# A change to a kernel

A Trainium2 kernel in raw Bass. Each change is traced through the code before it is run; then its result is given, and at the end why.

## The inputs

From the reference program:

~~~python
D_MODEL = 1024
BATCH = 1
SEQ = 256
DEPTH = 2
CHUNK = 64
PE_DIM = 256
EPS = 1e-6
M_HEADS = 4
M_DK = 256
M_DV = 256
M_QK = M_HEADS * M_DK
M_V = M_HEADS * M_DV
CONV_K = 4
R_HEADS = 4
R_DK = 256
R_DV = 512
R_QK = R_HEADS * R_DK
R_V = R_HEADS * R_DV
ROPE_BASE = 10000.0
D_FF = 4 * D_MODEL
IN_SIZES = (M_QK, M_QK, M_V, M_V, M_HEADS, M_HEADS, R_QK, R_QK, R_V, R_V, D_MODEL, D_MODEL)
N_IN = M_QK * 2 + M_V * 2 + M_HEADS * 2 + R_QK * 2 + R_V * 2 + D_MODEL * 2
F_GATE_OFFSET = M_QK * 2 + M_V * 2 + M_HEADS
GLA_HEADS = 4
GLA_VW = D_MODEL // 2
GLA_DV = GLA_VW // GLA_HEADS
GLA_KW = GLA_VW // 2
GLA_DK = GLA_KW // GLA_HEADS
GLA_LORA = 16
GLA_TAU = 16.0
GLA_CHUNK = 64
RWKV_W = D_MODEL - GLA_VW
RWKV_HEAD = 64
RWKV_HEADS = RWKV_W // RWKV_HEAD
RWKV_W_LORA = 32
RWKV_A_LORA = 32
RWKV_G_LORA = 96
RWKV_LNX_EPS = 64e-5
ATT_HEADS = 8
ATT_HEAD = D_MODEL // ATT_HEADS
IDX_HEADS = 8
IDX_DIM = 64
TOPK_MAX = 256
Q_BLOCK = 128
ROPE_THETA = 10000.0
NEG = -1e30
def setup_inputs(seed=0):
    out = dict(first_inputs(seed))
    for name, value in second_inputs(seed + 1).items():
        if name != "x":
            out[name + "_2"] = value
    return out
def setup_inputs(seed=0):
    import zlib
    import numpy as np
    out = dict(_drawn_inputs(seed))
    spreads = {}
    factors = {'conv_b': 5.812,
     'norm3_g': 3.933,
     'gla_a_b_2': 4.439,
     'gla_norm_g_2': 4.668,
     'rwkv_w2_2': 8.0,
     'rwkv_a0_2': 3.334,
     'rwkv_lnx_g_2': 2.856,
     'rwkv_lnx_b_2': 5.013}
    for name, (base, spread) in spreads.items():
        noise = np.random.default_rng([zlib.crc32(name.encode()), seed]).standard_normal(out[name].shape)
        drawn = base * np.exp(spread * noise) if base else spread * noise
        out[name] = __import__('jax').numpy.asarray(drawn.astype(out[name].dtype))
    for name, factor in factors.items():
        out[name] = (out[name] * factor).astype(out[name].dtype)
    return out
~~~

## The kernel

This version passes the check below. Parts that the changes do not touch are left out, as marked.

~~~python
from contextlib import ExitStack
import numpy as np
import concourse.bass as bass
from concourse import mybir
F32 = mybir.dt.float32
F32R = mybir.dt.float32r
U32 = mybir.dt.uint32
ALU = mybir.AluOpType
ACT = mybir.ActivationFunctionType
AXX = mybir.AxisListType.X
P = 128
D = 1024
S = 256
TT = S // P
KD = D // P
LAYERS = 2
CW = 512
KB = 4
TW = KB * CW
RAW = 4
SPLIT = 2
# ... lines 22 to 25 left out
NEG = 1e30
# ... lines 27 to 70 left out
CHUNK_T = 64
# ... lines 72 to 85 left out
EVEN, EVEN_OUT, ODD, ODD_OUT = 0, 12, 148, 156
PEER_Q, PEER_UV = (16, 160), (20, 164)
# ... lines 88 to 97 left out
JH = KEYS // 2
PAIRS = JH // 2
GT = 4
HOT = 3
GROUPS = S // GT
EXPERT_PAIRS = 2 * PAIRS
HELD = 48
EARLY = EXPERT_PAIRS - HELD
HELD_J = 2 * HELD
LATE_J = KEYS - HELD_J
SETS = 16
# ... lines 109 to 111 left out
TRIPLE = 21
# ... lines 113 to 125 left out
WEIGHED = [_p for _p in range(EXPERT_PAIRS) if TOKENS_BEFORE[_p]]
# ... lines 127 to 132 left out
def output_at(o):
    return HELD + o if o < EARLY else EXPERT_PAIRS + o
# ... lines 135 to 150 left out
CHUNK_B, TILE_B, READ_B = {}, {}, []
# ... lines 152 to 154 left out
        TILE_B[_name, _i] = _t + 2 * _i
        READ_B.append((_by, 1 + sum(b == _by for b, _ in READ_B)))
LO_BY_POOL = set(range(2, 25)) | set(range(27, HELD, 2))
# ... lines 158 to 169 left out
HALVES = tuple(slice(t * P, (t + 1) * P) for t in range(TT))
# ... lines 171 to 183 left out
CHUNKS = TT * CH
# ... lines 185 to 188 left out
ODD_PE = steps("it", "index0", "index1", "qt0", "qt1", "L00", "L10", "qt2", "qt3", "L01", "L11", "T00", "T01", "T10", "T11",
               "O00", "O10", "O01", "O11")
ODD_ACT = steps("it", "index0", "index1", "qt0", "qt1", "qt2", "qt3", "E00", "E01", "E10", "E11", "C00", "C01", "C10", "C11")
# ... lines 192 to 217 left out
        self.w_hi = sb("w_hi", [P, SPLIT, TW], F32R)
        self.w_lo = sb("w_lo", [P, SPLIT, TW], F32R)
        self.x = sb("x", [P, TT, D])
        self.lead = sb("lead", [P, LEAD])
        self.act_hi = sb("act_hi", [P, KD, S], F32R)
        self.act_lo = sb("act_lo", [P, KD, S], F32R)
        self.ident = self.lead[:, 0:P]
        self.small = self.lead[:, P:P + SMALL]
        self.const_lead = self.lead[:, P + SMALL:P + SMALL + CONSTS_B - CONST_LEAD]
        self.psum = [ctx.enter_context(nc.psum_tensor(f"bank{b}", [P, CW], F32)) for b in range(8)]
        self.raw_loaded = [sem(f"raw_loaded{r}") for r in range(RAW)]
        self.hi_ready = sem("hi_ready")
        self.lo_ready = sem("lo_ready")
        self.tile_used = sem("tile_used")
        self.x_ready = sem("x_ready")
        self.out_stored = sem("out_stored")
def first_block(nc, ctx, m, x_in, rows, cols, bgate, p_t, w_pe, final_row, identity, consts_a):
    raw, w_hi, w_lo, x, act_hi, act_lo, ident, psum = m.raw, m.w_hi, m.w_lo, m.x, m.act_hi, m.act_lo, m.ident, m.psum
    raw_loaded, hi_ready, lo_ready, tile_used, x_ready = m.raw_loaded, m.hi_ready, m.lo_ready, m.tile_used, m.x_ready
# ... lines 237 to 299 left out
    read_dve = sem("read_dve")
    std_ready = sem("std_ready")
    front_added = sem("front_added")
    half_done = sem("half_done")
# ... lines 304 to 345 left out
    with nc.Block() as block:
# ... lines 347 to 385 left out
        def _(pe):
# ... lines 387 to 399 left out
            def natural(base, k0, c, per, hi, lo, ready, tiles, half):
                for j in range(per) if tiles is None else tiles:
                    k = k0 + j
                    pe.wait_ge(hi_ready, base + (k + 1))
                    apart = half is not None and j == per - 1
# ... lines 405 to 476 left out
            def transposes(src, blocks, first=0):
                for b in range(first // 2, (first + blocks) // 2):
                    for k in (2 * b, 2 * b + 1):
                        for t in range(TT):
                            last = nc.tensor.transpose(psum[4 + b][:, (k % 2) * S + t * P:(k % 2) * S + (t + 1) * P],
                                                       src(k, t), ident)
                    last.then_inc(trans_done, 1)
            pe.wait_ge(ident_loaded, 16)
            for layer in range(LAYERS):
# ... lines 486 to 522 left out
                def normed(i):
                    for t in range(TT):
                        pe.wait_ge(xn_ready, TT * i + t + 1 + layer * A_LAYER["xn_ready"])
                        for k in range(KD):
                            last = nc.tensor.transpose(psum[4 + k // 2][:, (k % 2) * S + t * P:(k % 2) * S + (t + 1) * P],
                                                       gate[:, t, k * P:(k + 1) * P], ident)
                            if t == TT - 1 and k % 2:
                                last.then_inc(trans_done, 1)
# ... lines 531 to 566 left out
                def attend(h0, width, values, qk_ready, v_chunk, y_read, between, warmth=0):
# ... lines 568 to 577 left out
                    def scores(h):
                        if h >= 2:
                            pe.wait_ge(weighed_ready, h0 + h - 1 + layer * A_LAYER["weighed_ready"])
                        bank = psum[4 + h % 2]
# ... lines 582 to 662 left out
        def _(act):
            def split_hi(base, k, free=True):
                act.wait_ge(raw_loaded[k % RAW], base * (16 // RAW) + 16 * (k // RAW + 1))
                if free:
                    act.wait_ge(tile_used, base + (k - 1))
                nc.scalar.activation(w_hi[:, k % SPLIT, :], raw[:, k % RAW, :], ACT.Copy).then_inc(hi_ready, 1)
# ... lines 669 to 690 left out
            for layer in range(LAYERS):
# ... lines 692 to 695 left out
                def taken(name, i):
                    act.wait_ge(tile_used, base + (TILE[name, i] + PER_CHUNK[name]))
# ... lines 698 to 713 left out
                def mixed(first, k0, banks=range(KD // 2)):
                    for b in banks:
                        act.wait_ge(trans_done, first + b + 1 + layer * A_LAYER["trans_done"])
                        do(nc.scalar.activation(mix_hi[:, k0 + 2 * b:k0 + 2 * b + 2, :].rearrange("p k s -> p (k s)"),
                                                psum[4 + b][:, :], ACT.Copy), t_hi)
# ... lines 719 to 833 left out
                for half, (one, two) in enumerate((("ffa1", "ffa2"), ("ffb1", "ffb2"))):
                    for i in range(4):
# ... lines 836 to 843 left out
                        act.wait_ge(sq_ready, 4 * half + i + 1 + layer * A_LAYER["sq_ready"])
# ... lines 845 to 850 left out
                for i in range(2):
# ... lines 852 to 855 left out
                    for t in range(TT):
                        if i and t == 0:
                            act.wait_ge(half_done, 3 + layer * A_LAYER["half_done"])
# ... lines 859 to 867 left out
        def _(dve):
            def split_lo(base, k):
                dve.wait_ge(hi_ready, base + (k + 1))
                nc.vector.tensor_tensor(w_lo[:, k % SPLIT, :], raw[:, k % RAW, :], w_hi[:, k % SPLIT, :].bitcast(F32), ALU.subtract).then_inc(lo_ready, 1)
# ... lines 872 to 874 left out
            for layer in range(LAYERS):
# ... lines 876 to 879 left out
                def taken(name, i):
                    dve.wait_ge(tile_used, base + (TILE[name, i] + PER_CHUNK[name]))
# ... lines 882 to 885 left out
                def norm(i, name=None):
                    if i:
                        dve.wait_ge(half_done, i + layer * A_LAYER["half_done"])
# ... lines 889 to 911 left out
                def mixed(first, k0, banks=range(KD // 2)):
                    for b in banks:
                        dve.wait_ge(t_hi, first + b + 1 + layer * A_LAYER["t_hi"])
                        ks = slice(k0 + 2 * b, k0 + 2 * b + 2)
                        do(V.tensor_tensor(mix_lo[:, ks, :].rearrange("p k s -> p (k s)"), psum[4 + b][:, :],
                                           mix_hi[:, ks, :].rearrange("p k s -> p (k s)").bitcast(F32), ALU.subtract), t_lo)
# ... lines 918 to 1050 left out
                for i in range(2):
# ... lines 1052 to 1054 left out
                    for t in range(TT):
                        cs = slice(i * CW, (i + 1) * CW)
# ... lines 1057 to 1113 left out
                for i in range(2):
# ... lines 1115 to 1119 left out
                    for t in range(TT):
                        cs = slice(i * CW, (i + 1) * CW)
# ... lines 1122 to 1125 left out
                def add(name, i, t, signal):
                    cs = slice(i * CW, (i + 1) * CW)
                    do(V.tensor_tensor(x[:, t, cs], x[:, t, cs], psum[2 * (CHUNK[name, i] % 2) + t][:, :], ALU.add), signal)
                def residual(name, i):
                    taken(name, i)
                    for t in range(TT):
                        add(name, i, t, read_dve if t else None)
                stream("out", 0)
                residual("out", 0)
                dve.sem_inc(front_added, 1)
# ... lines 1136 to 1138 left out
                for half, (one, two) in enumerate((("ffa1", "ffa2"), ("ffb1", "ffb2"))):
                    for i in range(4):
# ... lines 1141 to 1143 left out
                        dve.wait_ge(ff_hi, 4 * half + i + 1 + layer * A_LAYER["ff_hi"])
                        do(V.tensor_tensor(mix_lo[:, 4 * i:4 * i + 4, :], conv[:, :, :], mix_hi[:, 4 * i:4 * i + 4, :].bitcast(F32), ALU.subtract), ff_lo)
                    for i in range(2):
                        last = half and i
                        stream(two, i, left=3 if last else 0)
                        if half:
                            r = row_of(two, i)
                            for t in range(TT):
                                cs = slice(i * CW, (i + 1) * CW)
# ... lines 1153 to 1157 left out
                        if half and i == 0:
                            dve.sem_inc(front_added, 1)
                norm(2, "ffb2")
                split_lo(base, TILE["peg", 0] + 1)
                for i in range(2):
# ... lines 1163 to 1165 left out
                    for t in range(TT):
                        dve.wait_ge(gated, 10 + TT * i + t + 1 + layer * A_LAYER["gated"])
                        cs = slice(i * CW, (i + 1) * CW)
# ... lines 1169 to 1171 left out
                    if i == 0:
                        dve.sem_inc(front_added, 1)
            dve.wait_ge(final_loaded, 16)
            for t in range(TT):
                dve.wait_ge(std_ready, TT * 3 * LAYERS + t + 1)
# ... lines 1177 to 1180 left out
def second_block(nc, ctx, m, base, erows, ecols, lora_w, side_w, keys, ln_rows, consts_b, spill, out):
    raw, w_hi, w_lo, x, act_hi, act_lo, ident, psum = m.raw, m.w_hi, m.w_lo, m.x, m.act_hi, m.act_lo, m.ident, m.psum
    raw_loaded, hi_ready, lo_ready, tile_used = m.raw_loaded, m.hi_ready, m.lo_ready, m.tile_used
    V, A = nc.vector, nc.scalar
# ... lines 1185 to 1191 left out
    small, const_lead = m.small, m.const_lead
# ... lines 1193 to 1317 left out
    c_hi = sb("c_hi", [P, 2, 2 * S], F32R, summing)
    c_lo = sb("c_lo", [P, 2, 2 * S], F32R, summing)
# ... lines 1320 to 1327 left out
    ln_rows_at = (ln_row_mix, ln_row_ffn, ln_row_mix, ln_row_ffn)
    buffer = {}
    before = {}
    holder = {}
    for _k in range(total):
        places = [_k - base - uv for uv in PEER_UV if 0 <= _k - base - uv < TRIPLE]
        buffer[_k] = places[0] % 3 if places else _k % SPLIT
        before[_k] = holder.get(buffer[_k])
        holder[buffer[_k]] = _k
    def hi_of(k):
        return w_hi3[:, :] if buffer[k] == SPLIT else w_hi[:, buffer[k], :]
    def lo_of(k):
        return w_lo3[:, :] if buffer[k] == SPLIT else w_lo[:, buffer[k], :]
# ... lines 1341 to 1348 left out
    x_ready = m.x_ready
# ... lines 1350 to 1352 left out
    half_done = sem("b_half_done")
    side_hi_ready, side_lo_ready = sem("side_hi_ready"), sem("side_lo_ready")
    read_act, read_dve = sem("b_read_act"), sem("b_read_dve")
# ... lines 1356 to 1377 left out
    c_hi_ready, c_lo_ready = sem("c_hi_ready"), sem("c_lo_ready")
    out_stored = m.out_stored
    def normed(n, t):
        return TT + TT * n + t + 1
    def wait_read(eng, c):
        by, count = READ_B[c]
        eng.wait_ge(read_act if by == "act" else read_dve, count)
    def wait_lo(eng, k):
        by_pool, count = LO_COUNT[k - base] if k >= base else (False, k + 1)
        eng.wait_ge(lo_pool if by_pool else lo_ready, count)
    block = ctx.enter_context(nc.Block())
    @block.sync
    def _(sp):
        def stream(first, end, source):
            for k in range(first, end):
                wait_lo(sp, k - RAW)
                sp.dma_start(raw[:, k % RAW, :], m.weights[source + k - first]).then_inc(raw_loaded[k % RAW], 16)
        at = base + RAW
        for layer in range(LAYERS):
            first = base + PEER_UV[layer]
            stream(at, first, at)
            for q in range(2 * EXPERT_PAIRS):
                k = first + q
                stream(k, k + 1, first + expert_at(q)[2])
                for s in range(SETS):
                    if q == PAIR_OF[SET_GROUPS * s + SET_GROUPS - 1] + RAW + 1:
                        sp.wait_ge(gates_read, GROUPS * layer + SET_GROUPS * (s + 1))
                        sp.dma_start(spill[s], staged[:, s % 2, :, :].rearrange("p j t -> p (j t)")).then_inc(spilled[s % 2], 16)
                    if q == output_at(s) + RAW:
                        if s == 0:
                            for b in range(2):
                                sp.wait_ge(spilled[b], 16 * (SETS // 2) * (layer + 1))
                        sp.wait_ge(c_lo_ready, EXPERT_PAIRS * layer + s + 1)
                        sp.dma_start(pairs_of(s, 1).rearrange("p j s -> p (j s)"), spill[s]).then_inc(reloaded, 16)
# ... lines 1412 to 1420 stand in the diff
        pool.dma_start(const_even[:, :], consts_b[:, 0:CONST_EVEN]).then_inc(b_const, 16)
        pool.dma_start(const_rest[:, :], consts_b[:, CONST_EVEN:CONST_LEAD]).then_inc(b_const, 16)
# ... lines 1423 to 1426 left out
        def ln_load(n):
            pool.dma_start(ln_rows_at[n][:, 0, :], ln_rows[2 * n].partition_broadcast(P)).then_inc(ln_loaded, 16)
            pool.dma_start(ln_rows_at[n][:, 1, :], ln_rows[2 * n + 1].partition_broadcast(P)).then_inc(ln_loaded, 16)
        def lo(k):
            pool.wait_ge(hi_ready, k + 1)
            nc.gpsimd.tensor_tensor(lo_of(k), raw[:, k % RAW, :], hi_of(k).bitcast(F32), ALU.subtract).then_inc(lo_pool, 1)
# ... lines 1433 to 1463 left out
        pool.wait_ge(x_ready, normed(1, TT - 1))
# ... lines 1465 to 1469 left out
    def _(pe):
        mm = nc.tensor.matmul
        def high_of(ki, split):
            if ki % 2 == 0:
                pe.wait_ge(tr_hi, split + ki // 2 + 1)
        def low_of(ki, split):
            if ki % 2 == 0:
                pe.wait_ge(tr_lo, split + ki // 2 + 1)
        wide_ident = ident.unsqueeze(1).broadcast_to([P, CW // P, P])
        def warm(bank, n):
            for _ in range(n):
                mm(psum[bank][:, :], ident, wide_ident, start=True, stop=True)
        def lead_in(bank):
            nc.tensor.transpose(psum[bank][:, 0:P], ident, ident)
        def natural(name, i, tiles=(0, 1), split=None, half=None):
# ... lines 1485 to 1521 stand in the diff
            if c >= 2:
                wait_read(pe, c - 2)
            for j in range(2):
                k = k0 + j
                pe.wait_ge(hi_ready, k + 1)
                place = lambda f: psum[2 * (c % 2) + f // 2][:, (f % 2) * S:(f % 2 + 1) * S]
                if split is not None:
                    parts = [(j * KB + kk_, f, slice(kk_ * CW + f * P, kk_ * CW + (f + 1) * P)) for kk_ in range(KB) for f in range(4)]
                    for ki, f, ws in parts:
                        if f == 0:
                            high_of(ki, split)
# ... lines 1533 to 1540 left out
                else:
                    parts = [(j * KB + kk_, f, slice(kk_ * CW + f * P, kk_ * CW + (f + 1) * P)) for f in range(4) for kk_ in range(KB)]
# ... lines 1543 to 1548 left out
                last.then_inc(tile_used, 1)
        def transposes(src, ready=None, warmth=(0, 0), halves=range(TT)):
            for t in halves:
                if ready is not None:
                    for _ in range(warmth[t]):
                        mm(psum[4][:, :].rearrange("p (k s) -> p k s", k=2)[:, :, HALVES[t]], ident, wide_ident[:, 0:2, :], start=True, stop=True)
                    pe.wait_ge(x_ready, normed(ready, t))
                for k in range(KD):
                    last = nc.tensor.transpose(psum[4 + k // 2][:, (k % 2) * S + t * P:(k % 2) * S + (t + 1) * P],
                                               src[:, t, k * P:(k + 1) * P], ident)
                    if t == TT - 1 and k % 2:
                        last.then_inc(tr_done, 1)
        pe.wait_ge(x_ready, TT)
        transposes(x, halves=(1,))
# ... lines 1563 to 1623 left out
        for t in range(TT):
            for c in range(CH):
                cs = slice(c * CHUNK_T, (c + 1) * CHUNK_T)
# ... lines 1627 to 1719 left out
        for n in range(CHUNKS):
            t, c = n // CH, n % CH
            cs, at = chunks[c], slice(n * CHUNK_T, (n + 1) * CHUNK_T)
# ... lines 1723 to 1741 left out
            for f, e, hs in head_of:
                last = mm(psum[4 * t][cs, hs], lrb[cs, t, e, f, 1, :], uu[cs, t, hs], start=False, stop=f == FT - 1 and e == 1)
# ... lines 1744 to 1749 left out
        pe.wait_ge(rw_out, TT)
        transposes(ymix)
# ... lines 1752 to 1758 stand in the diff
            wait_read(pe, CHUNK_B[f"pq{layer}", 1])
            for t in range(TT):
                for h in range(PH):
                    last = mm(psum[4 * (1 - t) + h // 2][:, (h % 2) * 2 * KEYS:(h % 2 + 1) * 2 * KEYS], pq[:, h, HALVES[t]], keys_sb[:, h, :],
# ... lines 1763 to 1765 left out
            tile, g0, p0, w0 = base + PEER_UV[layer], GROUPS * layer, EXPERT_PAIRS * layer, len(WEIGHED) * layer
# ... lines 1767 to 1777 left out
            def hidden(p):
                k = tile + hidden_at(p)
                pe.wait_ge(hi_ready, k + 1)
                if p - 2 in WEIGHED:
                    pe.wait_ge(weighed, w0 + WEIGHED.index(p - 2) + 1)
                elif p > 1:
                    pe.wait_ge(gelu_ready, p0 + p - 1)
                wh, wl = hi_of(k), lo_of(k)
                after = dict(GROUPS_IN.get(p, ()))
                done = 0
                def product(of, jj, by, **marks):
# ... lines 1789 to 1792 left out
                    if done == 3 * UNITS:
                        ins.then_inc(tile_used, 1)
                    if done % 3 == 0 and done // 3 - 1 in after:
                        gates(after[done // 3 - 1])
                for jj in range(2):
                    for kk_ in range(KD):
                        product(wh, jj, act_hi, start=kk_ == 0 and jj == 0, stop=False)
                        product(wh, jj, act_lo, start=False, stop=False)
                wait_lo(pe, k)
                for jj in range(2):
                    for kk_ in range(KD):
# ... lines 1804 to 1826 stand in the diff
                if p == SELECTED:
                    for t in range(TT):
# ... lines 1829 to 1833 left out
            for o in range(EARLY):
                output(o)
# ... lines 1836 to 1845 stand in the diff
        warm(4, 1)
        pe.wait_ge(odd_dve, ODD_DVE["turned"])
# ... lines 1848 to 1851 left out
        for n, src in enumerate((kn, kid)):
# ... lines 1853 to 1921 left out
    def _(act):
        do = Order(act, act_own)
        def split_hi(k):
            if k < total:
                act.wait_ge(raw_loaded[k % RAW], 16 * (k // RAW + 1))
                if before[k] is not None:
                    act.wait_ge(tile_used, before[k] + 1)
                A.activation(hi_of(k), raw[:, k % RAW, :], ACT.Copy).then_inc(hi_ready, 1)
        def stream(name, i, tiles=(0, 1)):
            for j in tiles:
                split_hi(base + TILE_B[name, i] + j + SPLIT)
        def taken(name, i):
            act.wait_ge(tile_used, base + TILE_B[name, i] + 2)
        def bank(name, i, t):
            return psum[2 * (CHUNK_B[name, i] % 2) + t]
        def split_t(first):
# ... lines 1938 to 1945 stand in the diff
            return ecol[:, ECOL[name] + i:ECOL[name] + i + 1]
        split_t(0)
        split_hi(base + 1)
# ... lines 1949 to 1953 left out
        taken("gqk", 0)
        for t in range(2):
            do(A.activation(gqk[:, 2 * t:2 * t + 2, :].rearrange("p f s -> p (f s)"), bank("gqk", 0, t)[:, :], ACT.Copy),
# ... lines 1957 to 2037 left out
        for t in range(TT):
            by_dve("stats", t)
# ... lines 2040 to 2047 stand in the diff
            for i in range(2):
                stream(f"pq{layer}", i, (0,))
                taken(f"pq{layer}", i)
                for t in range(2):
                    do(A.activation(pq[:, 4 * i + 2 * t:4 * i + 2 * t + 2, :].rearrange("p f s -> p (f s)"), bank(f"pq{layer}", i, t)[:, :], ACT.Copy),
# ... lines 2053 to 2060 left out
            tile, g0, p0, w0 = base + PEER_UV[layer], GROUPS * layer, EXPERT_PAIRS * layer, len(WEIGHED) * layer
            def gelu(p):
                act.wait_ge(tile_used, tile + hidden_at(p) + 1)
# ... lines 2064 to 2079 left out
            def upper(o):
# ... lines 2081 to 2083 left out
                if o > 1:
                    act.wait_ge(tile_used, tile + output_at(o - 2) + 1)
                if o in (WEIGHED[0], HELD):
                    act.wait_ge(weighed, w0 + WEIGHED.index(HELD - 1 if o < HELD else EXPERT_PAIRS - 1) + 1)
                if o < HELD:
                    A.activation(c_hi[:, o % 2, :].rearrange("p (j s) -> p j s", j=2), pairs_of(o, 1), ACT.Copy).then_inc(c_hi_ready, 1)
                else:
                    n = 2 * (o - HELD)
                    A.activation(c_hi[:, o % 2, :].rearrange("p (j s t) -> p s j t", j=2, s=SETS), late[:, :, n:n + 2, :], ACT.Copy).then_inc(c_hi_ready, 1)
            split_hi(tile + 2)
            for q in range(2 * EXPERT_PAIRS):
                kind, n, _ = expert_at(q)
                if kind == "hidden":
                    for g in mid_groups(n):
                        stage(g)
                    if n == LAST_GATED:
                        upper(0)
# ... lines 2101 to 2107 stand in the diff
                    for g in end_groups(n):
                        stage(g)
                elif n + 2 < EXPERT_PAIRS:
# ... lines 2111 to 2113 left out
                    do(A.activation(best[:, :, :, :], best[:, :, :, :], ACT.Exp), exp_ready)
                if q == SELECTED:
                    for t in range(TT):
# ... lines 2117 to 2123 stand in the diff
        stream("okv", 0)
        stream("oq", 0, (0,))
        act.wait_ge(odd_pe, ODD_PE["it"])
# ... lines 2127 to 2157 left out
                do(A.activation(pt[:, 2 * b:2 * b + 2, :, :].rearrange("p h s k -> p (h s k)"), psum[b][:, :], ACT.Copy), odd_act if b % 2 else None)
        for t, hh in UNITS_BY_HEADS:
# ... lines 2160 to 2167 stand in the diff
    def _(dve):
        do = Order(dve, dve_own)
        def bcast(ap, shape):
            return ap.broadcast_to(shape)
        def split_lo(k):
            if k < total and not LO_COUNT[k - base][0]:
                dve.wait_ge(hi_ready, k + 1)
                V.tensor_tensor(lo_of(k), raw[:, k % RAW, :], hi_of(k).bitcast(F32), ALU.subtract).then_inc(lo_ready, 1)
        def stream(name, i, tiles=(0, 1)):
            for j in tiles:
                split_lo(base + TILE_B[name, i] + j + SPLIT)
        def taken(name, i):
            dve.wait_ge(tile_used, base + TILE_B[name, i] + 2)
        def bank(name, i, t):
            return psum[2 * (CHUNK_B[name, i] % 2) + t]
        def split_t(first):
            for b in range(KD // 2):
                dve.wait_ge(tr_hi, first + b + 1)
                ks = slice(2 * b, 2 * b + 2)
                do(V.tensor_tensor(act_lo[:, ks, :].rearrange("p k s -> p (k s)"), psum[4 + b][:, :],
                                   act_hi[:, ks, :].rearrange("p k s -> p (k s)").bitcast(F32), ALU.subtract), tr_lo)
        def residual(t, n, src, signal=None):
# ... lines 2190 to 2202 stand in the diff
                do(V.bn_aggr(small[:, 24 + 2 * t:26 + 2 * t], st), ln_var)
                do.also(V.scalar_tensor_tensor(out=x[:, t, :], in0=x[:, t, :], scalar=small[:, 24 + 2 * t:25 + 2 * t], in1=ln_rows_at[n][:, 0, :],
                                               op0=ALU.subtract, op1=ALU.mult))
# ... lines 2206 to 2213 stand in the diff
        split_t(0)
        split_lo(base + 1)
# ... lines 2216 to 2256 left out
            do(V.tensor_scalar(rkind[:, f, :], cst("half"), ecolumn("r_k", f), None, ALU.mult))
        dve.wait_ge(even_act, EVEN_ACT["decays"])
        do(V.scalar_tensor_tensor(out=qin[:, :, :], in0=gqk[:, 0:2, :], scalar=GDK ** -0.5, in1=eb[:, :, :], op0=ALU.mult, op1=ALU.mult))
# ... lines 2260 to 2333 left out
        for n in range(2):
            end = (n + 1) * CHUNK_T - 1
# ... lines 2336 to 2397 left out
        for n in range(CHUNKS):
            t, c = n // CH, n % CH
            cs = slice(c * CHUNK_T, (c + 1) * CHUNK_T)
            dve.wait_ge(chain_pe, 2 * n + 1)
            do(V.tensor_copy(uu[cs, t, :], psum[4 * t + 1][cs, :]), chain_dve)
            if n == 0:
                end = (CHUNKS - 1) * CHUNK_T - 1
# ... lines 2405 to 2417 left out
        split_t(4)
        stream("eout", 0)
# ... lines 2420 to 2428 stand in the diff
            for i in range(2):
                stream(f"pq{layer}", i)
# ... lines 2431 to 2472 left out
            tile, g0, p0 = base + PEER_UV[layer], GROUPS * layer, EXPERT_PAIRS * layer
# ... lines 2474 to 2481 left out
            def apply(g):
                dve.wait_ge(gates_done, g0 + g + 1)
                dve.wait_ge(gelu_ready, p0 + PAIRS_BEFORE[g])
# ... lines 2485 to 2489 left out
            def weigh(p):
                dve.wait_ge(gelu_ready, p0 + p + 1)
# ... lines 2492 to 2500 left out
            def lower(o):
                dve.wait_ge(c_hi_ready, p0 + o + 1)
                if o < HELD:
                    halves = lambda ap: ap.rearrange("p (j s) -> p j s", j=2)
                    src = pairs_of(o, 1)
                else:
                    halves = lambda ap: ap.rearrange("p (j s t) -> p s j t", j=2, s=SETS)
                    n = 2 * (o - HELD)
                    src = late[:, :, n:n + 2, :]
                V.tensor_tensor(halves(c_lo[:, o % 2, :]), src, halves(c_hi[:, o % 2, :]).bitcast(F32), ALU.subtract).then_inc(c_lo_ready, 1)
# ... lines 2511 to 2518 left out
            split_lo(tile + FIRST_GATED)
# ... lines 2520 to 2522 left out
            for q in range(FIRST_GATED - 1, 2 * EXPERT_PAIRS):
                kind, n, _ = expert_at(q)
                if kind == "hidden":
                    for g in mid_groups(n):
                        apply(g)
# ... lines 2528 to 2534 stand in the diff
                        weigh(n)
                    for g in end_groups(n):
# ... lines 2537 to 2547 stand in the diff
            w = width // 2
            heads = dst.shape[1] // width
            cut = lambda ap: ap.rearrange("p (h n) -> p h n", n=width)
# ... lines 2551 to 2568 left out
        def index_score(t):
            n = (t + 1) * P
            dve.wait_ge(odd_act, ODD_ACT[f"index{t}"])
            for h in range(IH):
                wh = wi[:, t, h:h + 1]
# ... lines 2574 to 2641 left out
        dve.sem_inc(odd_dve, 1)
# ... lines 2643 to 2653 left out
        for n, (t, hh) in enumerate(UNITS_BY_HEADS):
            hs = slice(4 * hh, 4 * hh + 4)
            dve.wait_ge(att_hi, n + 1)
            do(V.tensor_tensor(act_lo[:, hs, HALVES[t]], psum[4 + 2 * t + hh][:, :].rearrange("p (h s) -> p h s", h=4),
                               act_hi[:, hs, HALVES[t]].bitcast(F32), ALU.subtract), att_lo)
        stream("oq", 1, (1,))
        stream("oout", 0)
# ... lines 2661 to 2671 stand in the diff
    with ctx:
        m = Common(nc, ctx, weights)
        spill = nc.dram_tensor("spill", (SETS, P, LATE_J * SET_T), F32, kind="Internal").ap()
        first_block(nc, ctx, m, x_in, rows, cols, bgate, p_t, w_pe, final_row, identity, consts_a)
        second_block(nc, ctx, m, LAYERS * TILES_A, erows, ecols, lora_w, side_w, keys, ln_rows, consts_b, spill, out)
def _weight_tiles(w):
    k, n = w.shape
    return w.reshape(k // (KB * P), KB, P, n // CW, CW).transpose(3, 0, 2, 1, 4).reshape(-1, P, TW)
def _cols(v):
    return v.reshape(-1, P).T
def _constants_a():
# ... lines 2683 to 2694 left out
    parts = {"cum": t >= p, "ones": np.ones((P, P)), "mask": np.where(t >= p, 0.0, NEG),
# ... lines 2696 to 2712 left out
        ws = {"bm": i["w_bm"][l], "br": i["w_br"][l], "out": i["w_out"][l], "ffa1": ff1[:, :2048], "ffa2": ff2[:2048],
              "ffb1": ff1[:, 2048:], "ffb2": ff2[2048:], "peg": i["w_pe_gate"][l]}
# ... lines 2715 to 2740 left out
def _constants_b():
# ... lines 2742 to 2749 left out
    parts = {"same_head": same, "upto": (p <= t) & same, "strict_upto": np.concatenate([q < u, q <= u], 1),
# ... lines 2751 to 2756 left out
def _expert_tiles(u, v):
    u = u.reshape(KEYS, KEYS // 2, 2, KD, P).transpose(1, 4, 3, 2, 0).reshape(KEYS // 2, P, TW)
    v = v.reshape(KEYS, KEYS // 2, 2 * D).transpose(1, 0, 2)
    tiles = []
# ... lines 2761 to 2763 left out
def _second_block_arrays(i):
# ... lines 2765 to 2767 left out
    gq, gk, gv, gg, gal, r, k, v, wl, al, gl = np.split(w_in, ends[:-1], 1)
# ... lines 2769 to 2783 left out
    for layer in range(LAYERS):
# ... lines 2785 to 2814 left out
~~~

## The check

Each version is built for the chip and then run in the instruction-level simulator with its race detector on. The run must end, and the outputs must be finite and agree with the reference within bounds. A version can fail by a data race, a semaphore race, a deadlock, NaN or inf, wrong values, a read of memory that it has not written, or a refusal by the build. The simulator fills memory that was never written with NaN and refuses most reads of bytes that still belong to an earlier tile. The race detector takes semaphore waits and drains, with what follows from them, as order. Queue order serves between TensorE's matmuls and transposes, except in the row-tile case below; on another engine it does not order a compute instruction's write after an earlier compute instruction's read, whatever the distance. It also counts as data races, when nothing orders them, two engines on one PSUM bank and 32-partition quadrant, reads included; two matmuls from different row tiles of one tiling mode into one bank and quadrant; and two Pool instructions in which different Q7 cores both read or both write the same 16 partitions, the cores being counted from each operand's start partition. A wait on an engine's compute instruction covers its earlier compute instructions. Most reads of SBUF or PSUM bytes last written under another tensor's name are refused, padding included.

## Change 1, to the kernel above

~~~diff
--- before.py
+++ after.py
@@ -1412,9 +1412,10 @@
             at = first + 2 * EXPERT_PAIRS
         stream(at, total, at)
         for t in range(TT):
-            sp.wait_ge(x_ready, normed(2 * LAYERS - 1, t))
-            sp.dma_start(out[:, t, :], x[:, t, :]).then_inc(out_stored, 16)
-        sp.wait_ge(out_stored, 16 * TT)
+            for n in range(2):
+                sp.wait_ge(x_ready, normed(2 * LAYERS - 1, 0) + 2 * t + n)
+                sp.dma_start(out[:, t, n * CW:(n + 1) * CW], x[:, t, n * CW:(n + 1) * CW]).then_inc(out_stored, 16)
+        sp.wait_ge(out_stored, 16 * TT * 2)
     @block.gpsimd
     def _(pool):
         pool.dma_start(side_raw[:, :, :], side_w).then_inc(side_loaded, 16)
@@ -1485,37 +1486,51 @@
             c, k0 = CHUNK_B[name, i], base + TILE_B[name, i]
             if c >= 2:
                 wait_read(pe, c - 2)
+            if half is not None:
+                for t in range(TT):
+                    dst = psum[2 * (c % 2) + t][:, :]
+                    for j in tiles:
+                        k = k0 + j
+                        blocks = [(j * KB + kk_, slice(kk_ * CW, (kk_ + 1) * CW)) for kk_ in range(KB)]
+                        pe.wait_ge(hi_ready, k + 1)
+                        for ki, ws in blocks:
+                            mm(dst, act_hi[:, ki, HALVES[t]], w_hi[:, k % SPLIT, ws], start=ki == 0, stop=False)
+                            mm(dst, act_lo[:, ki, HALVES[t]], w_hi[:, k % SPLIT, ws], start=False, stop=False)
+                        wait_lo(pe, k)
+                        for ki, ws in blocks:
+                            last = mm(dst, act_hi[:, ki, HALVES[t]], w_lo[:, k % SPLIT, ws], start=False, stop=ki == KD - 1)
+                        if t == TT - 1:
+                            last.then_inc(tile_used, 1)
+                    if t == 0:
+                        last.then_inc(half, 1)
+                return
             for j in tiles:
                 k = k0 + j
                 pe.wait_ge(hi_ready, k + 1)
-                apart = half is not None and j == 1
-                for group in [(t,) for t in range(TT)] if apart else [tuple(range(TT))]:
-                    blocks = [(j * KB + kk_, slice(kk_ * CW, (kk_ + 1) * CW)) for kk_ in range(KB)]
-                    if split is not None:
-                        for ki, ws in blocks:
-                            high_of(ki, split)
-                            for t in group:
-                                mm(psum[2 * (c % 2) + t][:, :], act_hi[:, ki, HALVES[t]], w_hi[:, k % SPLIT, ws], start=ki == 0, stop=False)
-                        wait_lo(pe, k)
-                        for ki, ws in blocks:
-                            for t in group:
-                                mm(psum[2 * (c % 2) + t][:, :], act_hi[:, ki, HALVES[t]], w_lo[:, k % SPLIT, ws], start=False, stop=False)
-                        for ki, ws in blocks:
-                            low_of(ki, split)
-                            for t in group:
-                                last = mm(psum[2 * (c % 2) + t][:, :], act_lo[:, ki, HALVES[t]], w_hi[:, k % SPLIT, ws], start=False, stop=ki == KD - 1)
-                    else:
-                        for ki, ws in blocks:
-                            for t in group:
-                                dst = psum[2 * (c % 2) + t][:, :]
-                                mm(dst, act_hi[:, ki, HALVES[t]], w_hi[:, k % SPLIT, ws], start=ki == 0, stop=False)
-                                mm(dst, act_lo[:, ki, HALVES[t]], w_hi[:, k % SPLIT, ws], start=False, stop=False)
-                        wait_lo(pe, k)
-                        for ki, ws in blocks:
-                            for t in group:
-                                last = mm(psum[2 * (c % 2) + t][:, :], act_hi[:, ki, HALVES[t]], w_lo[:, k % SPLIT, ws], start=False, stop=ki == KD - 1)
-                    if apart and 0 in group:
-                        last.then_inc(half, 1)
+                blocks = [(j * KB + kk_, slice(kk_ * CW, (kk_ + 1) * CW)) for kk_ in range(KB)]
+                if split is not None:
+                    for ki, ws in blocks:
+                        high_of(ki, split)
+                        for t in range(TT):
+                            mm(psum[2 * (c % 2) + t][:, :], act_hi[:, ki, HALVES[t]], w_hi[:, k % SPLIT, ws], start=ki == 0, stop=False)
+                    wait_lo(pe, k)
+                    for ki, ws in blocks:
+                        for t in range(TT):
+                            mm(psum[2 * (c % 2) + t][:, :], act_hi[:, ki, HALVES[t]], w_lo[:, k % SPLIT, ws], start=False, stop=False)
+                    for ki, ws in blocks:
+                        low_of(ki, split)
+                        for t in range(TT):
+                            last = mm(psum[2 * (c % 2) + t][:, :], act_lo[:, ki, HALVES[t]], w_hi[:, k % SPLIT, ws], start=False, stop=ki == KD - 1)
+                else:
+                    for ki, ws in blocks:
+                        for t in range(TT):
+                            dst = psum[2 * (c % 2) + t][:, :]
+                            mm(dst, act_hi[:, ki, HALVES[t]], w_hi[:, k % SPLIT, ws], start=ki == 0, stop=False)
+                            mm(dst, act_lo[:, ki, HALVES[t]], w_hi[:, k % SPLIT, ws], start=False, stop=False)
+                    wait_lo(pe, k)
+                    for ki, ws in blocks:
+                        for t in range(TT):
+                            last = mm(psum[2 * (c % 2) + t][:, :], act_hi[:, ki, HALVES[t]], w_lo[:, k % SPLIT, ws], start=False, stop=ki == KD - 1)
                 last.then_inc(tile_used, 1)
         def featured(name, i, split=None):
             c, k0 = CHUNK_B[name, i], base + TILE_B[name, i]
@@ -1752,7 +1767,7 @@
         natural("eout", 0, split=4)
         natural("eout", 1, half=half_done)
         def peer_layer(layer, split):
-            transposes(x, 2 * layer, (6, 5) if layer else (6, 6))
+            transposes(x, 2 * layer, (0, 13))
             featured(f"pq{layer}", 0, split=split)
             featured(f"pq{layer}", 1)
             pe.wait_ge(keys_loaded, 16 * (layer + 1))
@@ -1804,23 +1819,42 @@
                         product(wl, jj, act_hi, start=False, stop=kk_ == KD - 1 and jj == 1)
             def output(o):
                 k = tile + output_at(o)
-                begin, end = o == 0, o == EXPERT_PAIRS - 1
+                begin = o == 0
                 pe.wait_ge(hi_ready, k + 1)
                 pe.wait_ge(c_lo_ready, p0 + o + 1)
                 wh, wl = hi_of(k), lo_of(k)
-                for group in [(t,) for t in range(TT)] if end else [tuple(range(TT))]:
-                    parts = [(t, jj, c) for t in group for jj in range(2) for c in range(2)]
-                    for t, jj, c in parts:
-                        cs, ws = slice(jj * S + t * P, jj * S + (t + 1) * P), slice(jj * D + c * CW, jj * D + (c + 1) * CW)
-                        mm(psum[2 * t + c][:, :], c_hi[:, o % 2, cs], wh[:, ws], start=begin and jj == 0, stop=False)
-                        mm(psum[2 * t + c][:, :], c_lo[:, o % 2, cs], wh[:, ws], start=False, stop=False)
-                    wait_lo(pe, k)
-                    for t, jj, c in parts:
-                        cs, ws = slice(jj * S + t * P, jj * S + (t + 1) * P), slice(jj * D + c * CW, jj * D + (c + 1) * CW)
-                        last = mm(psum[2 * t + c][:, :], c_hi[:, o % 2, cs], wl[:, ws], start=False, stop=end and jj == 1)
-                    if end and 0 in group:
+                parts = [(t, jj, c) for t in range(TT) for jj in range(2) for c in range(2)]
+                for t, jj, c in parts:
+                    cs, ws = slice(jj * S + t * P, jj * S + (t + 1) * P), slice(jj * D + c * CW, jj * D + (c + 1) * CW)
+                    mm(psum[2 * t + c][:, :], c_hi[:, o % 2, cs], wh[:, ws], start=begin and jj == 0, stop=False)
+                    mm(psum[2 * t + c][:, :], c_lo[:, o % 2, cs], wh[:, ws], start=False, stop=False)
+                wait_lo(pe, k)
+                for t, jj, c in parts:
+                    cs, ws = slice(jj * S + t * P, jj * S + (t + 1) * P), slice(jj * D + c * CW, jj * D + (c + 1) * CW)
+                    last = mm(psum[2 * t + c][:, :], c_hi[:, o % 2, cs], wl[:, ws], start=False, stop=False)
+                last.then_inc(tile_used, 1)
+            def last_outputs():
+                final = EXPERT_PAIRS - 1
+                for t in range(TT):
+                    for c in range(2):
+                        for o in (final - 1, final):
+                            k = tile + output_at(o)
+                            if t == 0 and c == 0:
+                                pe.wait_ge(hi_ready, k + 1)
+                                pe.wait_ge(c_lo_ready, p0 + o + 1)
+                            wh, wl = hi_of(k), lo_of(k)
+                            places = [(slice(jj * S + t * P, jj * S + (t + 1) * P), slice(jj * D + c * CW, jj * D + (c + 1) * CW)) for jj in range(2)]
+                            for cs, ws in places:
+                                mm(psum[2 * t + c][:, :], c_hi[:, o % 2, cs], wh[:, ws], start=False, stop=False)
+                                mm(psum[2 * t + c][:, :], c_lo[:, o % 2, cs], wh[:, ws], start=False, stop=False)
+                            if t == 0 and c == 0:
+                                wait_lo(pe, k)
+                            for n, (cs, ws) in enumerate(places):
+                                last = mm(psum[2 * t + c][:, :], c_hi[:, o % 2, cs], wl[:, ws], start=False, stop=o == final and n == 1)
+                            if t == TT - 1 and c == 1 and o < final:
+                                last.then_inc(tile_used, 1)
                         last.then_inc(half_done, 1)
-                last.then_inc(tile_used, 1)
+                pe.sem_inc(tile_used, 1)
             mm(psum[7][:, 0:16], ident, ident[:, 0:16], start=True, stop=True)
             for p in range(HELD):
                 hidden(p)
@@ -1836,10 +1870,11 @@
             lead_in(7)
             for p in range(HELD, EXPERT_PAIRS):
                 hidden(p)
-            for o in range(EARLY, EXPERT_PAIRS):
+            for o in range(EARLY, EXPERT_PAIRS - 2):
                 output(o)
+            last_outputs()
         peer_layer(0, 8)
-        transposes(x, 1, (9, 7))
+        transposes(x, 1, (0, 13))
         natural("oqi", 0, split=12)
         natural("okv", 0)
         natural("oq", 0, (0,))
@@ -1938,8 +1973,8 @@
             for b in range(KD // 2):
                 act.wait_ge(tr_done, first + b + 1)
                 do(A.activation(act_hi[:, 2 * b:2 * b + 2, :].rearrange("p k s -> p (k s)"), psum[4 + b][:, :], ACT.Copy), tr_hi)
-        def layer_norm(n):
-            for t in range(TT):
+        def layer_norm(n, tokens=range(TT)):
+            for t in tokens:
                 act.wait_ge(ln_var, TT * n + t + 1)
                 do(A.activation(small[:, 32 + t:33 + t], small[:, 25 + 2 * t:26 + 2 * t], ACT.Sqrt, bias=cst("ln_eps")), ln_std)
         def ecolumn(name, i):
@@ -2040,8 +2075,9 @@
             do(A.activation(small[:, 8 * t:8 * t + 8], rstat[:, t, :, 1], ACT.Sqrt, bias=cst("lnx_eps")), rw_act)
         split_t(4)
         stream("eout", 0)
+        layer_norm(0, (0,))
         stream("eout", 1, (0,))
-        layer_norm(0)
+        layer_norm(0, (1,))
         def peer_layer(layer, t0):
             split_t(t0)
             split_hi(base + PEER_Q[layer] + 1)
@@ -2101,7 +2137,7 @@
                         upper(1)
                 if q < TRIPLE - 3:
                     split_hi(tile + q + 3)
-                elif q > TRIPLE - 3 and q < 2 * EXPERT_PAIRS - 1:
+                elif q > TRIPLE - 3 and q < 2 * EXPERT_PAIRS - 2:
                     split_hi(tile + q + 2)
                 if kind == "hidden":
                     gelu(n)
@@ -2117,7 +2153,9 @@
                         act.wait_ge(sel_t, 2 * layer + t + 1)
                         do(A.activation(ijg[:, :, HALVES[t]], psum[6 + t][:, 0:3 * P].rearrange("p (n s) -> p n s", n=3), ACT.Copy), ijg_ready)
         peer_layer(0, 8)
-        layer_norm(1)
+        layer_norm(1, (0,))
+        split_hi(base + ODD)
+        layer_norm(1, (1,))
         split_t(12)
         split_hi(base + ODD + 1)
         stream("oqi", 0)
@@ -2160,8 +2198,9 @@
             act.wait_ge(odd_pe, ODD_PE[f"O{t}{hh}"])
             do(A.activation(act_hi[:, 4 * hh:4 * hh + 4, HALVES[t]], psum[4 + 2 * t + hh][:, :].rearrange("p (h s) -> p h s", h=4), ACT.Copy), att_hi)
         stream("oout", 0)
+        layer_norm(2, (0,))
         stream("oout", 1, (0,))
-        layer_norm(2)
+        layer_norm(2, (1,))
         peer_layer(1, 16)
         layer_norm(3)
     @block.vector
@@ -2190,13 +2229,9 @@
             xs = x[:, t, n * CW:(n + 1) * CW]
             do(V.scalar_tensor_tensor(out=xs, in0=xs, scalar=ALPHA, in1=src, op0=ALU.mult, op1=ALU.add), signal)
             do.also(V.bn_stats(small[:, 40 + 12 * t + 6 * n:46 + 12 * t + 6 * n], xs))
-        def layer_norm(n, done, inputs):
+        def layer_norm(n, inputs):
             dve.wait_ge(ln_loaded, 32 * (n + 1))
             for t in range(TT):
-                if t == 0:
-                    dve.wait_ge(half_done, n + 1)
-                else:
-                    dve.wait_ge(tile_used, done)
                 inputs(t)
                 do.settle()
                 st = small[:, 40 + 12 * t:52 + 12 * t].rearrange("p (c k) -> p c k", c=2)
@@ -2206,8 +2241,23 @@
                 dve.wait_ge(ln_std, TT * n + t + 1)
                 do.also(V.reciprocal(small[:, 34 + t:35 + t], small[:, 32 + t:33 + t]))
                 do.settle()
-                do(V.scalar_tensor_tensor(out=x[:, t, :], in0=x[:, t, :], scalar=small[:, 34 + t:35 + t], in1=ln_rows_at[n][:, 1, :],
-                                          op0=ALU.mult, op1=ALU.add), x_ready)
+                for cs in (slice(0, CW), slice(CW, D)) if n == 2 * LAYERS - 1 else (slice(0, D),):
+                    do(V.scalar_tensor_tensor(out=x[:, t, cs], in0=x[:, t, cs], scalar=small[:, 34 + t:35 + t], in1=ln_rows_at[n][:, 1, cs],
+                                              op0=ALU.mult, op1=ALU.add), x_ready)
+        def mixed(name, halves):
+            def inputs(t):
+                if t == 0:
+                    dve.wait_ge(half_done, halves + 1)
+                else:
+                    taken(name, 1)
+                residual(t, 1, bank(name, 1, t)[:, :], read_dve if t else None)
+            return inputs
+        def both_chunks(halves):
+            def inputs(t):
+                for n in range(2):
+                    dve.wait_ge(half_done, halves + 2 * t + n + 1)
+                    residual(t, n, psum[2 * t + n][:, :])
+            return inputs
         def ecolumn(name, i):
             return ecol[:, ECOL[name] + i:ECOL[name] + i + 1]
         split_lo(base)
@@ -2420,9 +2470,8 @@
         taken("eout", 0)
         for t in range(TT):
             residual(t, 0, bank("eout", 0, t)[:, :], read_dve if t else None)
+        layer_norm(0, mixed("eout", 0))
         stream("eout", 1, (0,))
-        layer_norm(0, base + TILE_B["eout", 1] + 2,
-                   lambda t: residual(t, 1, bank("eout", 1, t)[:, :], read_dve if t else None))
         def peer_layer(layer, t0):
             split_t(t0)
             split_lo(base + PEER_Q[layer] + 1)
@@ -2528,7 +2577,7 @@
                     if n == LAST_GATED:
                         lower(0)
                         lower(1)
-                if q + 2 not in LO_BY_POOL and q < 2 * EXPERT_PAIRS - 1:
+                if q + 2 not in LO_BY_POOL and q < 2 * EXPERT_PAIRS - 2:
                     split_lo(tile + q + 2)
                 if kind == "hidden":
                     if n in WEIGHED:
@@ -2537,11 +2586,9 @@
                         apply(g)
                 elif n + 2 < EXPERT_PAIRS:
                     lower(n + 2)
-        def both_chunks(t):
-            for n in range(2):
-                residual(t, n, psum[2 * t + n][:, :])
         peer_layer(0, 8)
-        layer_norm(1, base + PEER_UV[0] + 4 * PAIRS, both_chunks)
+        layer_norm(1, both_chunks(1))
+        split_lo(base + ODD)
         split_t(12)
         split_lo(base + ODD + 1)
         def rope(dst, src, width, t, signal=None):
@@ -2661,11 +2708,10 @@
         taken("oout", 0)
         for t in range(TT):
             residual(t, 0, bank("oout", 0, t)[:, :], read_dve if t else None)
+        layer_norm(2, mixed("oout", 1 + 2 * TT))
         stream("oout", 1, (0,))
-        layer_norm(2, base + TILE_B["oout", 1] + 2,
-                   lambda t: residual(t, 1, bank("oout", 1, t)[:, :], read_dve if t else None))
         peer_layer(1, 16)
-        layer_norm(3, base + PEER_UV[1] + 4 * PAIRS, both_chunks)
+        layer_norm(3, both_chunks(2 + 2 * TT))
 def program(nc, x_in, weights, rows, cols, bgate, p_t, w_pe, final_row, identity, consts_a, erows, ecols, lora_w, side_w, keys, ln_rows,
             consts_b, out):
     ctx = ExitStack()
~~~

### Trace

**Step 1. The hunks.**
- SP tail: the output store becomes four half-row DMAs waiting on `x_ready`; the `out_stored` total becomes `16 * TT * 2`.
- `natural`: with `half` set, the loops run t outermost over both tiles, with a separate return. The other path keeps its order without `apart`.
- Warmth: (0, 13) replaces (6, 5), (6, 6) and (9, 7) into `psum[4]`.
- `output` loses its end case; `last_outputs` takes the final two tiles, signals `half_done` per bank and ends in `pe.sem_inc(tile_used, 1)`.
- ACT: `layer_norm` takes tokens; the split of tile `ODD` moves from the expert loop to after `layer_norm(1, (0,))`.
- DVE: `layer_norm` loses its own waits; `mixed` and `both_chunks` hold them. The last norm writes halves. `layer_norm(0)` and `layer_norm(2)` go before the trailing `stream`, and `split_lo(base + ODD)` moves.

**Step 2. Output stores.** `normed(3, 0)` is 2+2·3+0+1 = 9, so the waits are 9, 10, 11, 12. Before norm 3 the semaphore holds 2 from the first block plus 2 for each of norms 0 to 2, which is 8. Norm 3 adds four, in the order t0 first half, t0 second, t1 first, t1 second. Each DMA reads exactly the half whose increment it awaited, while DVE writes disjoint bytes. Four DMAs of 16 give 64, the full total awaited. The bias row is sliced with the same `cs`, so shapes match.

**Step 3. `half_done` counts.** eout 1 increments once, at t==0: value 1. `mixed("eout", 0)` waits for 1. `last_outputs` in layer 0 increments on each of four (t, c): 2 to 5. `both_chunks(1)` waits 1+2t+n+1 = 2, 3, 4, 5. oout 1 makes 6, and `mixed("oout", 1 + 2*TT)` waits for 6. Layer 1 makes 7 to 10, and `both_chunks(6)` waits 7 to 10. All from PE, in issue order; the counts agree.

**Step 4. `natural` with half.** For t=0 the j=0 tile starts with `start=ki == 0`, j=1 continues to ki=7 and signals `half`. For t=1 the other bank does the same and each tile increments `tile_used` once after its own last use. Can both tiles be resident? Tiles k0 and k0+1 occupy the two different `k % SPLIT` slots. `stream("eout", 0)` on ACT and DVE splits TILE+0+2 and TILE+1+2, which are both eout 1 tiles, before either engine enters the norm. So PE needs nothing from them mid-chunk. DVE reads bank 2(c%2) while PE writes bank 2(c%2)+1: different banks. The t=1 read waits `taken(name, 1)`, which is both tile increments. `read_dve` still increments only at t=1, so READ_B's counts stand.

**Step 5. Does the moved norm deadlock?** ACT order: `stream("eout", 0)`, norm t0, split of pq tile 0, norm t1. Norm t0 needs `ln_var` from DVE, which needs `half_done` 1 from PE. The pq split needs tile_used of eout 1 tile 0, which PE gives during t=1 without ACT. DVE in norm t0 waits `ln_std`, given by ACT before the pq split; in t1 it waits for ACT's second part, issued after that split. The low part of the pq tile comes after the norm on DVE, before `split_t`, and PE wants it only in `featured`. oout has the same chain with `layer_norm(2, ...)`. No cycle appears.

**Step 6. Warmth.** At t=1, after the t=0 transposes, 13 matmuls with `start=True` write columns 128:256 and 384:512 of `psum[4]`. Do they destroy the t=0 columns? By the Trainium skill's PSUM page, a first matmul clears bits, not data, so columns 0:128 and 256:384 keep their values; the t=1 transposes then overwrite the warmed columns. `split_t` reads only after `tr_done`, which comes with t==TT-1. With none at t=0, writes into bank 4 begin later than before, behind `x_ready`.

**Step 7. `last_outputs` operands.** KEYS/2 gives EXPERT_PAIRS = 64 (PEER_UV 20 plus 128 tiles reaches ODD 148). The loop now ends at o=61, tile q=125; final-1 = 62 and final = 63 are q=126 and 127. They sit beyond TRIPLE=21, in two alternate slots. `split_hi(tile + 127)` at q=125 waits for q=125's use, given by `output(61)`. The new bounds `q < 2 * EXPERT_PAIRS - 2` stop at q=125, so both tiles are still split by ACT and DVE. c slots are 0 and 1; `upper(63)` waits for `output_at(61)`, and `lower(63)` follows at n=61. Each tile's readiness is awaited at t=0, c=0 and holds afterwards. Accumulation continues from o=0's start flags, with no new start. Each bank receives both outputs, both jj, and three products; `ws` and `cs` are as before.

**Step 8. Release of tiles.** Tile 126's increment rides on the final `wl` matmul at t=1, c=1, o=62, after every use of it. Tile 127's is the bare `pe.sem_inc(tile_used, 1)`, since `last` already carries `half_done`. Could this increment come early? The Trainium skill's PSUM page warns that an increment on a trailing sequencer nop is no completion signal. If this one overtook, `act.wait_ge(tile_used, before[k] + 1)` for tile ODD could be met by it rather than by tile 126's increment. That would be a semaphore race and a write over `w_hi` being read.

What the check does: a wait on an engine's compute instruction covers its earlier compute instructions. The printed passing code also signals with `dve.sem_inc(front_added, 1)` straight after the residual adds and mixes `dve.sem_inc(odd_dve, 1)` with a counted semaphore; their consumers are not fully printed. Taken as an instruction of PE's stream whose wait covers earlier ones, the increment follows tile 126's. Its lowering is not printed, so this stays the main doubt.

**Step 9. Is data safe otherwise?** Tile 149 (ODD+1), in 147's slot, is split by ACT after `layer_norm(1, (1,))`. That hangs on `ln_var` t1, hence on `half_done` 5, the completion of the last matmul of all. So tile 127's slot is protected independently of the bare increment. Only tile 148 depends on the count being in order, since at that time ACT knows merely that the t0 banks are done.

**Step 10. Tile ODD's low part.** DVE does `split_lo(base + ODD)` after tile 147 and before ODD+1, the former `lo_ready` order. It waits `hi_ready`, which followed tile 146's release. PE needs it only in oqi, after `x_ready` for norm 1. ACT's split between norm tokens waits for PE alone, so DVE's t1 wait for `ln_std` resolves. In layer 1 the omitted split is tile+128 = base+292, apparently past the end, where the guard `k < total` made it empty.

**Step 11. Banks after the experts.** PE next writes banks 4 to 7, while DVE reads 0 to 3. oqi's first write to the low banks follows `transposes(x, 1, ...)`, whose `x_ready` waits come after both tokens' residual reads. No conflict remains there.

**Step 12. Weighing.** Counts, banks, slots and engine order agree throughout. The riskiest access is ACT's write of tile ODD into the slot of tile 126, closed by `last.then_inc(tile_used, 1)` at o < final, provided the bare `sem_inc` follows it in order. The forecast is a pass, with a semaphore race as the chief alternative.

Verdict before the run: it passes the check (chance of passing: 73 in 100).

### Result

The version failed with a semaphore race.

~~~text
SemaphoreRace: Activation (I-27461) waits for semaphore $106 tile_used >= 347, which can be met by PE (I-20147) (incremented it to 347) and also by PE (I-20154) (incremented it to 348): on hardware the wait may pass after either.
~~~

## Trying a fix

Step 8 found this fault. PE I-20147 is tile 126's increment to 347, and I-20154, seven instructions on, is the bare `pe.sem_inc(tile_used, 1)` to 348; Activation's wait for 347 guards tile `ODD`. The bare increment must follow completion of the last matmul.

~~~diff
--- before.py
+++ after.py
@@ -1855,4 +1855,5 @@
                                 last.then_inc(tile_used, 1)
                         last.then_inc(half_done, 1)
+                pe.wait_ge(half_done, (1 + 2 * TT) * (layer + 1))
                 pe.sem_inc(tile_used, 1)
             mm(psum[7][:, 0:16], ident, ident[:, 0:16], start=True, stop=True)
~~~

PE now waits for `half_done` 5 in layer 0 and 10 in layer 1, the values of its own last matmul there. That completion covers tile 126's increment, so 348 follows 347. No other engine feeds this wait, hence no deadlock, and no count changes. What remains is a second fault hidden by the first, for instance in the half-row `x_ready` increments, whose `Order` helper is not printed. A pass is likely. Chance of passing: 86 in 100.

The patched version passed the check.

The run confirms that ordering the bare increment behind `half_done` removes the race and that nothing else in change 1 fails the check; the patched version was not run on a chip. The patch cures the fault. It gives up PE dispatching past `last_outputs` before its final matmul has completed, and keeps the change otherwise. No run tested a single hunk of the change alone.

## Why change 1 failed

The deciding rule is on the Trainium skill's PSUM page: a sequencer instruction waits only for earlier work to be dispatched, while an increment attached to a matmul fires on completion. On a chip (not run), ACT could overwrite `w_hi` slot 0 while queued t = 1 matmuls still read it. Before the change, `output` attached each tile's `last.then_inc(tile_used, 1)` to a matmul.

The trace in hindsight. Step 8 found the pair and the consequence, then let it go: "Taken as an instruction of PE's stream whose wait covers earlier ones, the increment follows tile 126's." That clause concerns waiting on an engine's compute instruction. It does not make a sequencer increment wait for queued matmuls, and the PSUM page cited in the same step denies it. The `dve.sem_inc` precedents prove nothing about PE, and "Its lowering is not printed" was no obstacle, because the page lists semaphore ops among sequencer instructions.

Step 9 had already shown that tile 148 depends on that count alone, so the printed lines sufficed: a wait for base + 147, and two unordered increments to base + 147 and base + 148.

Step 10's "`hi_ready`, which followed tile 146's release" counts the tile from base (it is 126 of the expert tiles) and rests on the same unproved order. The same step's "waits for PE alone" leaves out `raw_loaded`; this is harmless, since SP's load of tile 148 waits only for the low part of tile 144, which is made before the norm. DVE's own `split_lo(base + ODD)` is safe because it comes after both tokens of `layer_norm(1, ...)`. Step 12's "Counts, banks, slots and engine order agree throughout" is therefore false, and it closed the access with "provided the bare `sem_inc` follows it in order", a condition that change 1 does not meet and the wait in the patched version supplies. The `half_done` values in step 3 and the tile numbers in step 7 hold, and the patched version's wait relies on the former.

To carry over. When a change replaces an increment attached to a matmul by a bare `sem_inc` on a semaphore that matmuls also increment, check each wait for a lower count than the one it brings: the bare increment is not ordered after matmuls still in flight, so it can race unless something orders it after that wait or after the increments that the wait counts.
